# Modulated two-branch gated attention and feed-forward block with split-float matmuls

A Trainium2 kernel in Tile, and a series of changes to it. Each change is traced through the code, then its result is given.

The kernel modulates the input into high and low parts `hT` and multiplies by weights split the same way, with `mm3` adding three matmuls per product into one PSUM tile. A first loop over `order` mixes gate products with query and key/value groups, and `side_step` issues the queued post-processing between them. Attention then runs unit by unit on score tiles of `ps2`, which reuses the eight banks of `ps1`, and the feed-forward part forms seven half-width products whose results are scaled by a gain as they are added to the output sums. TensorE does the products, ScalarE the table functions and copies, VectorE and GpSimd the elementwise work, and DMA queues move weights and spilled tiles. Tile derives the waits from reads and writes, and a slot passes to the next tile of its tag when all users of the former tile have finished.

## The inputs

The reference program's inputs, by name, type and shape:

~~~text
x: float32 [1, 1024, 1024]
c: float32 [1, 1024]
ctx: float32 [1, 256, 1024]
c_ctx: float32 [1024]
w_mod: float32 [1, 1024, 6144]
b_mod: float32 [1, 6144]
w_in: float32 [1, 1024, 3584]
b_in: float32 [1, 3584]
attn_sink: float32 [1, 8]
q_norm_g: float32 [1, 64]
k_norm_g: float32 [1, 64]
w_branch_a: float32 [1, 512, 1024]
w_branch_b: float32 [1, 512, 1024]
w_out: float32 [1, 1024, 1024]
ln1_g: float32 [1, 1024]
ln1_b: float32 [1, 1024]
w_up: float32 [1, 1024, 5632]
conv_w: float32 [1, 3, 5632]
conv_b: float32 [1, 5632]
w_down: float32 [1, 2816, 1024]
ln2_g: float32 [1, 1024]
ln2_b: float32 [1, 1024]
~~~

## The kernel

This version passes the check below. Parts that the changes do not touch are left out, as marked.

~~~python
from contextlib import ExitStack
import concourse.bass as bass
import concourse.tile as tile
from concourse import mybir
from concourse._compat import with_exitstack
F32 = mybir.dt.float32
R32 = mybir.dt.float32r
AF = mybir.ActivationFunctionType
ALU = mybir.AluOpType
AX = mybir.AxisListType
P = 128
D = 1024
T = 1024
NC = 256
KT = 8
NT = 8
HD = 64
NK = T + NC
PW = NK + HD
FF = 2816
NF = FF // P
GRID = 64
LN_EPS = 1e-5
QK_EPS = 1e-6
ALPHA = 2.0 ** 0.25
HALF = 512
FBIG = 3.0e38
POOL_LO = (1,), (2, 6)
PLAG = 3, 2
VL = 1
NXT = 17
LAG = 3, 3
FILL = (18, 25), (25, 31)
XPOS = 2
SPAN = 0.8, 0.85
# ... lines 36 to 38 left out
NCL = 3
S1 = 0, 1
KVB = 2
GORD = 3, 4, 4, 1, 4
PWB = 5
DAH = 3
D3AT = (7, 5), (7, 9), (4, 1), (4, 4), (4, 7), (4, 10), (5, 2)
NXS = 5
RAWB = 3
PSU = 6, 7, 2, 3, 4, 5, 0, 1
PSO = 4, 5, 0, 1, 7, 6, 2, 3
UE = "vector", "vector", "vector", "vector", "vector", "gpsimd", "gpsimd"
GAP = 1
NWARM = 5, 8
WRING = 4
LN1_S = slice(0, 512), slice(512, 768), slice(768, 1024)
VOFF = 0.0
VSPAN = 1.0
VSC = 0, 1
DNS = {u0 + 2 * n + (u0 == 22): (n, j0, j1) for u0, j0, j1 in ((18, 0, 4), (22, 4, 8), (26, 8, 11)) for n in range(3)}
# ... lines 59 to 65 left out
):
# ... lines 67 to 69 left out
    PSUM = bass.MemoryType.PSUM
    def split(src, hi, lo, hi_eng, lo_eng):
        if hi_eng is nc.scalar:
            nc.scalar.copy(hi, src)
        elif hi_eng is nc.gpsimd:
            nc.gpsimd.tensor_scalar(out=hi, in0=src, scalar1=1.0, scalar2=0.0, op0=ALU.mult, op1=ALU.add)
        else:
            hi_eng.tensor_copy(hi, src)
        lo_eng.tensor_tensor(out=lo, in0=src, in1=hi.bitcast(F32), op=ALU.subtract)
    def mm3(ps, a, b, start, stop, resumed=False):
        nc.tensor.matmul(ps, a[0], b[0], start=start, stop=False, skip_group_check=resumed)
        nc.tensor.matmul(ps, a[0], b[1], start=False, stop=False, skip_group_check=resumed)
        nc.tensor.matmul(ps, a[1], b[0], start=False, stop=stop, skip_group_check=resumed)
    const = ctx.enter_context(tc.tile_pool(name="const", bufs=1, side="left"))
    def ctile(shape, dt, name):
        return const.tile(shape, dt, tag=name, name=name)
    onec = ctile([P, 1], F32, "onec")
    sinkb = ctile([P, 8], F32, "sinkb")
    mhalf = ctile([P, 8], F32, "mhalf")
    identr = ctile([P, P], R32, "identr")
    identc = ctile([P, P + KT], F32, "ident")
    ident, negsink = identc[:, 0:P], identc[:, P:P + KT]
    modc = ctile([P, 48], F32, "modc")
    bmc = ctile([P, 48], F32, "bmc")
    modx = ctile([P, 16], F32, "modx")
    bgc = ctile([P, 16], F32, "bgc")
    ln1c = ctile([P, 16], F32, "ln1c")
    ln2c = ctile([P, 16], F32, "ln2c")
# ... lines 98 to 105 left out
    dpool = ctx.enter_context(tc.tile_pool(name="dpool", bufs=1, space=bass.MemoryType.DRAM))
    NH = NF // 2
    td = [dpool.tile([P, 4, HALF], F32, tag=f"td{j}", name=f"td{j}") for j in range(NH)]
    g2d = [dpool.tile([P, T], F32, tag=f"g2{j}", name=f"g2d{j}") for j in range(NH)]
    zd = [dpool.tile([P, T], F32, tag=f"zd{f}", name=f"zd{f}") for f in range(KT)]
    sgd = [dpool.tile([P, T], F32, tag=f"sg{f}", name=f"sgd{f}") for f in range(2 * KT)]
    hp = tc.alloc_tile_pool(name="hp", bufs=1, side="left", reuse_waits="tile")
    hfree = [(hp, f"H{n}") for n in range(19)]
    hslot = {}
    def ht(name, shape=(P, T), dt=F32):
        hslot[name] = pool, tag = hfree.pop(0)
        return pool.tile(list(shape), dt, tag=tag, name=name, bufs=1)
    def hput(*names):
        for n in names:
            hfree.append(hslot.pop(n))
    qp = tc.alloc_tile_pool(name="qp", bufs=1, side="right", reuse_waits="tile")
    maskr = qp.tile([P, 2, P], R32, tag="mask", name="maskr")
    ph1 = tc.alloc_tile_pool(name="ph1", bufs=1, side="right", reuse_waits="tile")
    ps1 = tc.alloc_tile_pool(name="ps1", bufs=8, space=PSUM, reuse_waits="tile")
    def acc_tile(name, dt=F32):
        return ps1.tile([P, 512], dt, tag="acc", name=name)
    ropet = ht("ropet", (P, 2, NT, HD))
    ropec, ropes = ropet[:, 0], ropet[:, 1]
    gcol = ph1.tile([P, 2, HD], F32, tag="gcol", name="gcol")
    def pw(name, shape=(P, 512), dt=F32):
        return ph1.tile(list(shape), dt, tag="pw", name=name, bufs=PWB)
    def raw(name):
        return ph1.tile([P, 512], F32, tag="raw", name=name, bufs=RAWB)
    def wsplit(wr, nm, le="vector"):
        wh = ph1.tile([P, 512], R32, tag="wp", name=f"wh{nm}", bufs=8)
        wl = ph1.tile([P, 512], R32, tag="wp", name=f"wl{nm}", bufs=8)
        split(wr, wh, wl, nc.scalar, getattr(nc, le))
        return wh, wl
    def bias_tile(src, nm):
        b = ph1.tile([P, 512], F32, tag="bias", name=nm, bufs=2)
        nc.sync.dma_start(b, src.partition_broadcast(P))
        return b
    hTp = tc.alloc_tile_pool(name="hTp", bufs=1, side="right", reuse_waits="tile")
    sc, scc = ht("sc"), ht("scc")
    rows = {}
    def spread_load(src, n, engs):
        rows[n] = ht(f"row{n}")
        hput(f"row{n}")
        for m, eng in enumerate(engs):
            w = P // len(engs)
            eng.dma_start(rows[n][m * w:(m + 1) * w], src.partition_broadcast(w))
    def tmp(name):
        t = ht(name)
        hput(name)
        return t
    def mod(w, row, bias, o):
        nc.vector.tensor_tensor_reduce(out=w, in0=w, in1=row, scale=1.0, scalar=bias, op0=ALU.mult, op1=ALU.add,
                                       accum_out=o)
    hT = []
    Q = {}
    st1 = {}
    def load_w(k):
        wr1[k] = wr = raw(f"wr{k}")
        nc.sync.dma_start(wr, w_qb[k])
    wr1 = {}
    def load1(k):
        wm = [tmp(f"wm{j}_{k}") for j in (0, 1)]
        x = tmp(f"xr{k}")
        for j in (1, 0):
            nc.sync.dma_start(wm[j], wmodT[j * 8 + k])
        load_w(k)
        for s in (slice(0, HALF), slice(HALF, T)) if k == 0 else (slice(0, T),):
            nc.sync.dma_start(x[:, s], xT[k][:, s])
        st1[k] = wm, x
    def product(j, k):
        col = j * 8 + k
        mod(st1[k][0][j], sc, bmc[:, col:col + 1], modc[:, col:col + 1])
    def modulate(k):
        last = k + 1 == KT
        lo, hi = slice(0, HALF), slice(HALF, T)
        def w_low():
            nc.vector.tensor_tensor(out=w0[-1][1], in0=wr1[k + 1], in1=w0[-1][0].bitcast(F32), op=ALU.subtract)
        hh = hTp.tile([P, T], R32, tag="hT", name=f"hh{k}", bufs=16)
        hl = hTp.tile([P, T], R32, tag="hT", name=f"hl{k}", bufs=16)
        a, b = modc[:, k:k + 1], modc[:, 8 + k:9 + k]
        x = st1[k][1]
        def high(*ss):
            for s in ss:
                nc.scalar.activation(hh[:, s], x[:, s], AF.Identity, bias=a, scale=b)
        def plain(*ss):
            for s in ss:
                nc.scalar.activation(x[:, s], x[:, s], AF.Identity, bias=a, scale=b)
        def low(*ss):
            for s in ss:
                nc.vector.tensor_tensor(out=hl[:, s], in0=x[:, s], in1=hh[:, s].bitcast(F32), op=ALU.subtract)
# ... lines 196 to 201 left out
        if not last:
            w0.append([ph1.tile([P, 512], R32, tag="wp", name=f"w{a}qb{k + 1}", bufs=8) for a in "hl"])
            nc.scalar.copy(w0[-1][0], wr1[k + 1])
            product(1, k + 1)
            if k:
# ... lines 207 to 209 left out
        low(*halves)
        if not last and k < 3:
            if k == 0:
                product(0, 1)
            w_low()
        hT.append((hh, hl))
    loads = ctx.enter_context(ExitStack())
    E = mybir.EngineType
# ... lines 218 to 220 left out
    nc.scalar.activation(sinkb[:, 0:1], onec, AF.Silu)
    load1(0)
    acc = [acc_tile(f"q1acc{t}") for t in range(NT)]
    def warm(n):
        for _ in range(NWARM[n]):
            nc.tensor.matmul(acc[5][:, 0:P], onesf, onesf, start=True, stop=True)
    warm(0)
    nc.scalar.activation(negsink, negsink, AF.Silu)
# ... lines 229 to 231 left out
    w0 = [[ph1.tile([P, 512], R32, tag="wp", name=f"w{a}qb0", bufs=8) for a in "hl"]]
    hs = slice(0, HALF), slice(HALF, T)
    for k in range(KT):
        nc.tensor.transpose(acc[6 + k // 4][:, k % 4 * P:(k % 4 + 1) * P], negsink[:, k:k + 1].to_broadcast([P, P]), ident)
    warm(1)
    for a in (0, 1):
        nc.scalar.copy(sc[:, hs[a]], acc[6 + a])
        mod(st1[0][0][1][:, hs[a]], acc[6 + a], modx[:, 0:1] if a else bmc[:, 8:9], modc[:, 8:9] if a else modx[:, 0:1])
    product(0, 0)
    split(wr1[0], *w0[0], nc.scalar, nc.vector)
    modulate(0)
    mtmp = pw("mtmp")
    for k in range(KT):
# ... lines 245 to 251 left out
        else:
            nc.scalar.activation(scc, rows[1], AF.Silu)
        h, w = hT[k], w0[k]
        ts = [slice(t * P, (t + 1) * P) for t in range(NT)]
        if k == KT - 1:
            for t, s in enumerate(ts):
                mm3(acc[t], (h[0][:, s], h[1][:, s]), w, False, True)
            continue
        g0, g1 = range(0, 4), range(4, 8)
# ... lines 261 to 273 left out
    def prepare():
        nc.vector.tensor_scalar(out=gcol[:, 0], in0=gcol[:, 0], scalar1=0.125, scalar2=None, op0=ALU.mult)
        nc.vector.tensor_copy(maskr.rearrange("p a b -> p (a b)"), mtmp[:, 0:2 * P])
        nc.vector.tensor_copy(identr, ident)
        nc.vector.tensor_scalar(out=negsink, in0=sinkb, scalar1=-1.0, scalar2=None, op0=ALU.mult)
    def bc(ap, H):
        return ap.unsqueeze(1).to_broadcast([P, H, HD])
# ... lines 281 to 299 left out
    def rms_square(x3, sq):
        nc.scalar.activation(sq.rearrange("p (h d) -> p h d", d=HD), x3, AF.Square)
    def rms_scale(x3, H, nm, sq, ss=None, late=False):
        if not late:
            rms_square(x3, sq)
        if ss is None:
            ss = ph1.tile([P, 8], F32, tag="ss", name=f"ss{nm}", bufs=4)[:, 0:H]
# ... lines 307 to 311 left out
    def rms_power(ss, H):
        nc.gpsimd.tensor_tensor(out=ss, in0=ss, in1=mhalf[:, 0:H], op=ALU.pow)
    def rms_apply(x3, H, ss):
        nc.vector.tensor_tensor(out=x3, in0=x3, in1=ss.unsqueeze(2).to_broadcast([P, H, HD]), op=ALU.mult)
    def q_evac(br, t, acc, bias):
        if t % 2 == 0:
            Q[br, t] = ht(f"Q{br}_{t}", (P, 2, 512))
# ... lines 319 to 324 left out
    def qtile(br, t):
        return Q[br, t - t % 2][:, t % 2]
    def qpost(br, t):
        q = qtile(br, t)
        q3 = q.rearrange("p (h d) -> p h d", d=HD)
        if br == 0:
            def r0():
                rope(nc.gpsimd if t % 3 == 2 else nc.vector, q, q, 8, ropec[:, t], ropes[:, t], f"q0_{t}")
            return [r0]
        st = {}
        def s1():
            st["tb"] = ph1.tile([P, 2, HD], F32, tag="tb", name=f"tbq{t}", bufs=4)
            gfold(st["tb"], 0, t, nc.gpsimd)
            rms_square(q3, sqq[0][:, t % 2])
        def s1b():
            rms_scale(q3, 8, f"q{t}", sqq[0][:, t % 2], pqs[:, t], True)
            if t == NT - 1:
                sqq.clear()
                hput("sqq")
        def s1c():
            rms_power(pqs[:, t], 8)
            nc.gpsimd.tensor_scalar(out=nqs[:, t], in0=pqs[:, t], scalar1=-1.0, scalar2=0.0, op0=ALU.mult, op1=ALU.add)
        def s2():
            tb = st["tb"]
            rope(nc.gpsimd if t % 3 == 2 else nc.vector, q, q, 8, tb[:, 0], tb[:, 1], f"q1_{t}")
        return [s1, s1b, s1c, s2]
# ... lines 351 to 353 left out
    KL, KC, VT = [], [], []
    def kv_alloc():
        KL.extend(ht(f"KL{h}", dt=R32) for h in range(4))
        KC.append(ht("KC", (P, 4, NC), R32))
        VT.extend(ht(f"VT{t}", (P, 2, 4, P), R32) for t in range(5))
    def kv_post(t, kv):
        st = {}
        kb = kv[:, 128:256].rearrange("p (h d) -> p h d", d=HD)
        def s1():
            vt = VT[t // 2][:, t % 2]
            v3 = kv[:, 256:512].rearrange("p (h d) -> p h d", d=HD)
            nc.scalar.copy(vt[:, :, 0:HD], v3)
            tp = pw(f"ktp{t}")
            st["tp"] = tp = [tp[:, n * P:(n + 1) * P] for n in range(4)]
            st["ss"] = rms_scale(kb, 2, f"k{t}", tp[3])
            if t < NT:
                st["tb"] = ph1.tile([P, 2, HD], F32, tag="tb", name=f"tbk{t}", bufs=4)
# ... lines 371 to 373 left out
        def s2():
# ... lines 375 to 379 left out
            else:
                nc.gpsimd.tensor_tensor(out=kb, in0=kb, in1=bc(gcol[:, 1], 2), op=ALU.mult)
            st["ks"] = ks = pw(f"ks{t}", (P, 4, P), R32)
            k3 = kv[:, 0:256].rearrange("p (h d) -> p h d", d=HD)
            split(k3, ks[:, :, 0:HD], ks[:, :, HD:P], nc.vector, nc.vector)
        def s3():
            ks = st["ks"]
            tr = acc_tile(f"ktr{t}", R32).rearrange("p (h q) -> p h q", h=4)
            for h in range(4):
                nc.tensor.transpose(tr[:, h], ks[:, h], identr)
            if t < NT:
                for h in range(4):
                    (nc.vector.tensor_copy if t == NT - 1 else nc.scalar.copy)(KL[h][:, t * P:(t + 1) * P], tr[:, h])
            else:
                nc.scalar.copy(KC[0][:, :, (t - NT) * P:(t - NT + 1) * P], tr)
        return [s1] + [lambda: None] * GAP + [s2, s3]
    data = mybir.DependencyInfo(mybir.DependencyClass.Sync, mybir.DependencyReason.DATA)
    class Unit:
        def __init__(self, br, i, g):
            self.br, self.i, self.g = br, i, g
            self.id = f"{br}_{i}_{g}"
            if br == 1:
                self.k0, self.w, self.nc_ = 0, T, 2
                self.kt = list(range(10))
            else:
                w = [j for j in (i - 1, i, i + 1) if 0 <= j < NT]
                self.k0, self.w, self.nc_ = w[0] * P, len(w) * P, 1
                self.kt = w + [8, 9]
            self.n = br * 2 * NT + i * 2 + g
        def qprep(self, mk=None):
            nm = self.id
            q3 = qtile(self.br, self.i)[:, self.g * 256:(self.g + 1) * 256].rearrange("p (h d) -> p h d", d=HD)
            qs = qp.tile([P, 4, P], R32, tag="qs", name=f"qs{nm}", bufs=2)
            split(q3, qs[:, :, 0:HD], qs[:, :, HD:P], nc.gpsimd, nc.gpsimd)
            tr = (mk or pt_tile)(f"qtr{nm}", R32)
            for h in range(4):
                nc.tensor.transpose(tr[:, h * P:(h + 1) * P], qs[:, h], identr)
            q1 = qp.tile([P, 512], R32, tag="q1", name=f"q1{nm}", bufs=2)
            q2 = qp.tile([P, 512], R32, tag="q2", name=f"q2{nm}", bufs=2)
            nc.scalar.copy(q1, tr)
            nc.sync.dma_start(q2[0:HD].bitcast(F32), q1[HD:P].bitcast(F32))
            nc.sync.dma_start(q2[HD:P].bitcast(F32), q1[0:HD].bitcast(F32))
            self.q = q1, q2
        def qk(self, o, h, ks, stop=True):
            hs = slice(h * P, (h + 1) * P)
            nc.tensor.matmul(o, self.q[0][:, hs], ks, start=True, stop=False)
            nc.tensor.matmul(o, self.q[1][:, hs], ks, start=False, stop=stop)
        def begin(self):
            self.nm = small(f"nm_{self.id}", (P, 4))
            self.sm = small(f"sm_{self.id}", (P, 4))
            self.other = negsink[:, self.g * 4:self.g * 4 + 4]
        def qscale(self, t):
            return t[:, self.i, self.g * 4:self.g * 4 + 4]
        def lat(self, h):
            kh = self.br * 2 + self.g
            s = None if self.w == 256 and h in S1 else s_tile(f"s{self.id}_{h}")
            if s is None:
                s = pt_tile(f"s{self.id}_{h}")
                self.qk(s[:, 0:256], h, KL[kh][:, self.k0:self.k0 + 256], False)
                if self.i == 0:
                    nc.tensor.matmul(s[:, 128:256], identr, maskr[:, 1], start=False, stop=True)
                else:
                    nc.tensor.matmul(s[:, 0:128], identr, maskr[:, 0], start=False, stop=True)
                self.qk(s[:, 256:512], h, KC[0][:, kh])
                o = s
# ... lines 445 to 448 left out
            else:
                w = self.w
                l = s[:, 512 - w:512]
                self.qk(l, h, KL[kh][:, self.k0:self.k0 + w], False)
                if w == 384:
                    nc.tensor.matmul(l.rearrange("p (a b) -> p a b", b=P)[:, 0::2, :], identr, maskr,
                                     start=False, stop=True)
                elif self.i == 0:
                    nc.tensor.matmul(l[:, 128:256], identr, maskr[:, 1], start=False, stop=True)
                else:
                    nc.tensor.matmul(l[:, 0:128], identr, maskr[:, 0], start=False, stop=True)
                self.qk(s[:, 512:512 + NC], h, KC[0][:, kh])
                o = s[:, 512 - w:512 + NC]
            hs = slice(h, h + 1)
            if self.br:
                row, out = self.p[:, h, 0:NK], self.p[:, h, 0:T]
# ... lines 465 to 485 left out
        def norm(self):
            nc.vector.reciprocal(self.sm, self.sm)
        def rows(self):
            tr = pt_tile(f"str{self.id}")
            nc.tensor.transpose(tr[0:4, 0:P], self.sm, ident)
            self.rb = att.tile([P, 2, P], F32, tag="rb", name=f"rb{self.id}", bufs=2)
# ... lines 492 to 496 left out
            dn = dpool.tile([4, P], F32, tag=f"dn{self.id}", name=f"dn{self.id}")
# ... lines 498 to 514 left out
        def value_steps(self):
# ... lines 516 to 519 left out
            def tr_step(n):
                tr = pt_tile(f"ptr{nm}_{n}", R32)
                for h in range(4):
                    i = nc.tensor.transpose(tr[:, h * P:(h + 1) * P], self.bits[:, h, n * P:(n + 1) * P], identr)
                    tc.add_manual_dep(i.ins, self.owner, data, reason="the row's words are read under another type")
                tr = tr.bitcast(F32)
                hi = att.tile([P, 512], R32, tag="pth", name=f"pth{nm}_{n}", bufs=5)
                lo = att.tile([P, 512], R32, tag="ptl", name=f"ptl{nm}_{n}", bufs=5)
# ... lines 528 to 537 left out
            def av_step(n):
                first = self.left == len(kt)
                self.left -= 1
                if first:
                    self.av = ps2.tile([P, 512], F32, tag="av", name=f"av{nm}")
# ... lines 543 to 546 left out
            def out_step():
                av = self.av
                up = att.tile([HD, 512], F32, tag="up", name=f"up{nm}", bufs=1)
                ot = att.tile([P, 2, P], F32, tag="ot", name=f"ot{nm}", bufs=1)
# ... lines 551 to 582 left out
    def wd_sums(n, j0, j1):
        def a(r, c):
            return w_dn[c * NH + j0:c * NH + j1][:, :, 4 * r:4 * r + 4].rearrange("n p f q -> p n (f q)")
        def put(key, src, *more):
            tag = tokens.pop()
            t = dpool.tile([P, j1 - j0, HALF], F32, tag=tag, name=f"sd{key}_{j0}")
# ... lines 589 to 605 left out
    def fetch_raw():
        while raws[0] < len(rawq) and raws[0] - raws[1] < RAWB:
            gi, k, a = key = rawq[raws[0]]
            raws[0] += 1
            if gi == "g":
                wr = raw(f"wg{k}_{a}")
                nc.sync.dma_start(wr.rearrange("p (a b) -> p a b", b=P), w_g[k][:, 4 * a:4 * a + 4])
                rawt[key] = wr, None
                continue
            nm, src, tiles = groups[gi]
            wr, cx = raw(f"w{nm}{k}"), None
            nc.sync.dma_start(wr, src[k])
            if NT in tiles:
                cx = ph1.tile([P, NC], F32, tag="cx", name=f"cx{k}", bufs=2)
                nc.sync.dma_start(cx, ctxT[k])
            rawt[key] = wr, cx
    def prefetch(gi, k):
# ... lines 623 to 637 left out
        if cx is not None:
            nc.scalar.activation(cx, cx, AF.Identity, bias=modx[:, k:k + 1], scale=modx[:, 8 + k:9 + k])
            c = [ph1.tile([P, NC], R32, tag="ch", name=f"c{a}{k}", bufs=4) for a in "hl"]
            split(cx, *c, nc.vector, nc.vector)
# ... lines 642 to 648 left out
    def fetch():
        n = len(fetched)
        if n < total:
            pool, tag = wring[n % WRING]
            w = pool.tile([P, T], F32, tag=tag, name=f"wml{n}", bufs=1)
            nc.sync.dma_start(w, wmodT[late[n][0]])
            fetched.append(w)
    def mods(us):
        span[0] += us
        while done[0] < min(int(total * span[0] / span[1] + 0.01), total):
            col, row, o = late[done[0]]
            fetch()
            mod(fetched[done[0]], row, bmc[:, col:col + 1], o)
            done[0] += 1
            if done[0] == total:
                hput("sc", "scc")
                hfree.extend(wring + sring)
                kv_alloc()
    sgp = [None]
    negb = lnx[:, 31:32]
    def gate(f, hf):
        ps = acc_tile(f"g{f}_{hf}")
        s = slice(hf * HALF, (hf + 1) * HALF)
        for k in range(KT):
            h, l = ready["g", f][k // 4]
            n = slice(k % 4 * P, (k % 4 + 1) * P)
            mm3(ps, (h[:, n], l[:, n]), (hT[k][0][:, s], hT[k][1][:, s]), k == 0, k == KT - 1)
        if done[0] < total:
            if hf == 0:
                pool, tag = sring[f % 2]
                sgp[0] = pool.tile([P, 2, HALF], F32, tag=tag, name=f"sg{f}", bufs=1)
            sg = sgp[0][:, hf]
        else:
            sg = ph1.tile([P, HALF], F32, tag="sg", name=f"sg{f}_{hf}", bufs=2)
        if f + 1 < 2 * KT:
            nc.scalar.activation(sg, ps, AF.Sigmoid, bias=bgc[:, f:f + 1])
            nc.scalar.dma_start(sgd[f][:, s], sg)
        else:
            nc.scalar.activation(sg, ps, AF.Exp, bias=negb, scale=-1.0)
            nc.gpsimd.tensor_scalar(out=sg, in0=sg, scalar1=1.0, scalar2=1.0, op0=ALU.mult, op1=ALU.add)
            nc.vector.reciprocal(sg, sg)
            nc.sync.dma_start(sgd[f][:, s], sg)
    queue = [qpost(1, t) for t in range(NT)]
    gates = list(range(2 * KT))
    flight = []
    slow = [True]
    turn = [0]
    def side_step():
        turn[0] += 1
        n = 0 if slow[0] and turn[0] % 2 else 1
        run = flight + queue[:n]
        del queue[:n]
        flight.clear()
        for t in run:
            t.pop(0)()
            if t:
                flight.append(t)
    order = []
    for gi, n in zip((2, 3, 0, 1, None), GORD):
# ... lines 708 to 715 left out
    bias_qa = bias_tile(b_qa, "bias_qa")
    ahead = [2 if gi in (0, 2, 3) else 4 for gi, _ in order]
    span[1] = sum(6 * KT if gi == "g" else 1.5 * len(groups[gi][2])
                  for gi, _ in order[:order.index((0, KT - 1)) + 1])
    nxt = 0
    for n, (gi, k) in enumerate(order):
# ... lines 722 to 724 left out
        if gi != "g":
            fetch_raw()
        while nxt < len(order) and sum(ahead[n:nxt + 1]) <= 8:
            prefetch(*order[nxt])
            nxt += 1
        if gi == "g":
            for hf in (0, 1):
                gate(k, hf)
                mods(3 * KT)
                if not turn[0]:
                    prepare()
                    nc.vector.tensor_scalar(out=bias_qa, in0=bias_qa, scalar1=0.125, scalar2=None, op0=ALU.mult)
                    nc.vector.tensor_scalar(out=negb, in0=bgc[:, 2 * KT - 1:2 * KT], scalar1=-1.0, scalar2=None,
                                            op0=ALU.mult)
                side_step()
                if hf == 0:
                    fetch_raw()
            continue
        nm, src, tiles = groups[gi]
        if k == 0:
            acc = {t: acc_tile(f"acc{nm}{t}") for t in tiles}
            slow[0] = gi > 1
        w, c = ready.pop((gi, k))
        for t in tiles:
            if t < NT:
                s = slice(t * P, (t + 1) * P)
                a = hT[k][0][:, s], hT[k][1][:, s]
            else:
                s = slice((t - NT) * P, (t - NT + 1) * P)
                a = c[0][:, s], c[1][:, s]
            mm3(acc[t], a, w, k == 0, k == KT - 1)
        mods(1.5 * len(tiles))
        if k == KT - 1:
            for t in sorted(tiles, key=lambda t: (t < NT, t)):
                if gi < 2:
                    kv = ph1.tile([P, 512], F32, tag="kv", name=f"kv{t}", bufs=KVB)
                    nc.vector.tensor_tensor(out=kv, in0=acc[t], in1=bias_kv, op=ALU.add)
                    queue.append(kv_post(t, kv))
                else:
                    q_evac(0, t, acc[t], bias_qa)
                    queue.append(qpost(0, t))
            if gi == 0:
                queue += [[lambda u=u: units[u].qprep(acc_tile)] for u in (0, 1)]
            if gi == 1:
                side_step()
        elif not slow[0] or k % 2:
            side_step()
    while queue or flight:
        side_step()
    hput("ropet")
    hTp.release()
    ph1.release()
    ps1.release()
    opool = tc.alloc_tile_pool(name="opool", bufs=1, side="left", reuse_waits="tile")
    O = {}
    def otile(br, hf, hl, g):
        key = br, hf, hl, g
        if key not in O:
            O[key] = opool.tile([P, 2, HALF], R32, tag="O", name="O%d%d%d%d" % key, bufs=12)
        return O[key]
    att = tc.alloc_tile_pool(name="att", bufs=1, side="right", reuse_waits="tile")
    ps2 = tc.alloc_tile_pool(name="ps2", bufs=1, space=PSUM, reuse_waits="tile")
    def pt_tile(name, dt=F32):
        return ps2.tile([P, 512], dt, tag="pt", name=name, bufs=3)
    def s_tile(name):
        return ps2.tile([P, T], F32, tag="s", name=name, bufs=2)
    def s_half(name):
        return s_tile(name)[:, 0:HALF]
    def p_tile(u, name, dt=F32):
        return att.tile([P, 4, PW], dt, tag=f"p{u.n % 2}", name=name, bufs=1)
    side = ht("side", (P, 2, 512))
    turn = [0]
    def side_tile():
        turn[0] ^= 1
        return side[:, turn[0]]
    def small(name, shape):
        return att.tile(list(shape), F32, tag=name.split("_")[0], name=name,
                        bufs=4)
    avq = []
    clk = [0]
    def av_issue(flush=False):
        while avq:
            u = avq[0][0]
# ... lines 808 to 816 left out
    def branch_steps(br, wsrc, halves, wpool, engs, f2s=range(4)):
        steps = []
        w = {}
        def ld(f, key):
            r = wpool.tile([P, 4, P], F32, tag="wraw", name=f"rwb{br}_{key}", bufs=2)
# ... lines 822 to 825 left out
            else:
                h, l = (wpool.tile([P, 4, P], R32, tag=f"w{a}", name=f"{a}wb{br}_{key}", bufs=1) for a in "hl")
# ... lines 828 to 842 left out
        for n, f in enumerate(fs):
# ... lines 844 to 846 left out
            if n + 1 + br < len(fs):
                steps.append(lambda f=fs[n + 1 + br]: ld(f, f"{f}_{halves[0]}"))
        return steps
    def done(br, i, g):
        if g and i % 2:
            hput(f"Q{br}_{i - 1}")
        if g and i == NT - 1:
            hput(f"KL{br * 2}", f"KL{br * 2 + 1}")
    fill = []
    nu = len(units)
    vq = []
    for u in range(nu + 1):
        vs, fs = [], []
        while vq and (vq[0] <= u - VL or vq[0] >= 16 or u >= 17):
            vs += units[vq.pop(0)].value_steps()
        ss = []
        if u < nu:
            ss = units[u].score_steps()
            if u + 2 < nu:
                ss.append(units[u + 2].qprep)
        if u == 31:
            first = branch_steps(1, w_b, (0, 1), att, (nc.gpsimd, nc.gpsimd), (0,))
            first[0]()
        for hf, (u0, u1) in enumerate(FILL):
            if u == u0:
# ... lines 872 to 875 left out
        if u < nu:
            ss = [units[u].context] + ss
        seq = []
        for lst, of, sp in ((ss, 0.0, SPAN[u >= 17]), (vs, VOFF, VSPAN), (fs, 0.0, 1.0)):
            for n, st_ in enumerate(lst):
                seq.append((of + sp * (n + 0.5) / len(lst), st_))
        for _, st_ in sorted(seq, key=lambda e: e[0]):
            st_()
        while adds:
            t, m = adds.pop(0)
            nc.gpsimd.dma_start(t, m, accum_op=ALU.add)
        if u in DNS:
            wd_sums(*DNS[u])
        if u < nu:
            vq.append(u)
            done(units[u].br, units[u].i, units[u].g)
    av_issue(True)
    nc.sync.dma_start(cvw, conv)
    nc.sync.dma_start(cvb, convb)
    hput("KC", "side", *[f"VT{t}" for t in range(5)])
    def weight(src, nm, n=8, tag="w", he=None, le=None, rtag="raw"):
        if rtag:
            r = post.tile([P, 8, P], F32, tag=rtag, name=f"r{nm}", bufs=3)[:, 0:n]
# ... lines 899 to 904 left out
        else:
            pool = wq if tag == "w" else post
            h, l = (pool.tile([P, 8, P], R32, tag=tag, name=f"{a}{nm}", bufs=4)[:, 0:n] for a in "hl")
        split(r, h, l, he or nc.gpsimd, le or nc.gpsimd)
        return h, l
    wb = {}
    with tc.manual_schedule(engines={mybir.EngineType.DVE, mybir.EngineType.Activation}):
        first[1]()
        wb[1] = weight(w_b[1], "wb1", 8, tag=None, he=nc.gpsimd, le=nc.vector, rtag=None)
        for n in (3, 2, 4):
            first[n]()
    ps2.release()
    att.release()
    qp.release()
    hput("wf1")
    za = tc.alloc_tile_pool(name="za", bufs=1, side="right", reuse_waits="tile")
    wq = tc.alloc_tile_pool(name="wq", bufs=1, side="right", reuse_waits="tile")
    ps3 = tc.alloc_tile_pool(name="ps3", bufs=1, space=PSUM, reuse_waits="tile")
    hfree += [(za, f"Z{n}") for n in range(16)]
    def tm(name, dt=F32, w=T):
        return post.tile([P, w], dt, tag="m", name=name, bufs=4)
    def big(name):
        return ps3.tile([P, T], F32, tag="big", name=name, bufs=3)
    def sml(name, w=512):
        return ps3.tile([P, w], F32, tag="sml", name=name, bufs=2)
    def hsl(hf):
        return slice(hf * HALF, (hf + 1) * HALF)
    def gemm(ps, w, a, n, halves=(0, 1)):
        for k in range(n):
            for hf in halves:
                s = hsl(hf)
                mm3(ps[:, s], (w[0][:, k], w[1][:, k]), (a[k][0][:, s], a[k][1][:, s]), k == 0, k == n - 1)
    mrg = []
    zt_ = {}
    def zv(f, s):
        hf = s.start // HALF
        return zt_[f % 4, hf][:, f // 4, s.start - hf * HALF:s.stop - hf * HALF]
# ... lines 942 to 984 left out
    post = tc.alloc_tile_pool(name="post", bufs=1, side="left", reuse_waits="tile")
# ... lines 986 to 990 left out
    def tiny(name):
        return post.tile([P, 8], F32, tag="tiny", name=name, bufs=6)
    sqs = []
    def ln_flush():
        while sqs:
            sqs.pop(0)()
    def ln_add(zf, zs, zq, s, first, nm, qe, se):
        w = s.stop - s.start
        ln_flush()
# ... lines 1000 to 1017 left out
    def drain(keep=0):
        while len(pend) > keep:
            pend.pop(0)[1]()
            clock[0] = 0.0
    def ln_steps(zs, zq, s, nm, emit, first, gap, gap2, each, pm=2, order=range(KT)):
# ... lines 1023 to 1047 left out
        def cast():
# ... lines 1049 to 1054 left out
            mean = post.tile([P, HALF], F32, tag="mrs", name=f"mb{nm}", bufs=2)[:, 0:w]
# ... lines 1056 to 1068 left out
    zs, zq = tm("zs1"), tm("zq1")
    def wout_z(f, s, ps, first):
        nc.vector.scalar_tensor_tensor(out=zv(f, s), in0=ps, scalar=modc[:, 16 + f:17 + f], in1=zv(f, s),
                                       op0=ALU.mult, op1=ALU.add)
        ln_add(zv(f, s), zs, zq, s, first, f"a{f}_{s.start}", nc.vector,
               nc.vector if s.start else nc.gpsimd)
    tp = {}
    def affine(o, f, src):
        nc.scalar.activation(o, src, AF.Identity, bias=lnx[:, 8 + f:9 + f], scale=lnx[:, f:f + 1])
    def residual(o, f, src):
        nc.scalar.activation(o, src, AF.Identity, bias=lnx[:, 24 + f:25 + f], scale=lnx[:, 16 + f:17 + f])
    def sub(e, o, a, b, op=ALU.subtract):
        e.tensor_tensor(out=o, in0=a, in1=b, op=op)
# ... lines 1082 to 1112 left out
        def parts(a, e):
            for p in "hl":
                tp[a + p, k] = ht(f"T{a}{p}_{k}", (P, 2, HALF), R32)
            nc.scalar.copy(tp[a + "h", k], st[a])
            sub(e, tp[a + "l", k], st[a], tp[a + "h", k].bitcast(F32))
        def s1():
            st["13"] = t = tm(f"t13_{k}").rearrange("p (a q) -> p a q", a=2)
            sub(nc.vector, t[:, 1], b12, b11)
            sub(nc.gpsimd, t[:, 0], b22, b12)
        def s2():
            st["24"] = t = tm(f"t24_{k}").rearrange("p (a q) -> p a q", a=2)
            sub(nc.vector, t[:, 1], b22, st["13"][:, 1])
            sub(nc.gpsimd if k % 2 else nc.vector, t[:, 0], b21, t[:, 1])
            hput(f"z{k}_0", f"v{k}")
        return [s1, s2, lambda: parts("13", nc.vector), lambda: parts("24", nc.vector)]
    def opnd(name, k):
        if name[0] == "B":
            t = tp["B", k + 4 * (name[1] == "2"), int(name[2]) - 1]
            return t[:, 0], t[:, 1]
        a, n = {"T3": ("13", 0), "T1": ("13", 1), "T4": ("24", 0), "T2": ("24", 1)}[name]
        return tp[a + "h", k][:, n], tp[a + "l", k][:, n]
    def mm_ticked(o, w, a, s, n=KT):
        for k in range(n):
            mm3(o, (w[0][:, k], w[1][:, k]), (a[k][0][:, s], a[k][1][:, s]), k == 0, k == n - 1)
            tick((s.stop - s.start) / 0.8)
    npair = [0]
    upw = {}
    def ring(name, shape, dt=R32, which=None):
        pool, tag = ((wq, "w"), (post, "wd"))[npair[0] % 2 if which is None else which]
        npair[0] += which is None
        return pool.tile(list(shape), dt, tag=tag, name=name, bufs=4)
    def wring(src, nm, n=8, le=None, which=None):
        r = post.tile([P, 8, P], F32, tag="raw", name=f"r{nm}", bufs=3)[:, 0:n]
        nc.sync.dma_start(r, src)
        h, l = (ring(f"{a}{nm}", (P, 8, P), which=which)[:, 0:n] for a in "hl")
        split(r, h, l, nc.scalar, le or (nc.gpsimd if npair[0] % 4 else nc.vector))
        return h, l
    def up_weights(j, gv, which=None):
        upw[j, gv] = wring(w_up[2 * j + gv], f"wu{gv}_{j}", le=nc.vector, which=which)
    def y_pair(f, s, first=False):
        w = s.stop - s.start
        ps = big(f"y{f}_{s.start}_{w}")
# ... lines 1155 to 1158 left out
    def ln1(si):
        return ln_steps(zs, zq, LN1_S[si], f"a{si}", emit1, LN1_F[si], *LN1_D[si], order=(0, 4, 1, 5, 2, 6, 3, 7))
# ... lines 1161 to 1191 left out
    def dload(p, k, mk):
        w, g = dsrc(p, k)
        n = nraw[0] % (3 + len(xs))
        nraw[0] += 1
        pool, tag, bufs = (post, "raw", 3) if n < 3 else (*xs[n - 3], 1)
        r = pool.tile([P, 2, HALF], F32, tag=tag, name=f"rd{p}_{k}", bufs=bufs)
        o = r[:, 0]
        nc.sync.dma_start(o.rearrange("p (a b) -> p a b", b=P) if len(w.shape) == 3 else o, w)
        nc.sync.dma_start(r[:, 1], g)
        if p == 2:
            nc.gpsimd.dma_start(td[k][:, 2], r[:, 1], accum_op=ALU.add)
        h, l = (mk(f"{a}d{p}_{k}", (P, 2, HALF), R32) for a in "hl")
        split(r, h, l, nc.scalar, nc.vector)
        return h, l
    nraw = [0]
# ... lines 1207 to 1209 left out
    def dnext():
        if len(dq) < DAH and dseq:
            dq.append(dload(*dseq.pop(0), ring))
    prods = {"A11": "B11", "S2": "T2", "S1": "T1", "S3": "T3", "A12": "B21", "S4": "B22", "A22": "T4"}
    wsrc, wtile, wraw = {}, {}, {}
    ups = {}
    def conv3(t, u, c):
        nc.scalar.activation(t, u, AF.Identity, bias=cvb[:, c:c + 1], scale=cvw[:, c, 1:2])
        nc.vector.scalar_tensor_tensor(out=t[:, 1:T], in0=u[:, 0:T - 1], scalar=cvw[:, c, 0:1], in1=t[:, 1:T],
                                       op0=ALU.mult, op1=ALU.add)
        nc.vector.scalar_tensor_tensor(out=t[:, 0:T - 1], in0=u[:, 1:T], scalar=cvw[:, c, 2:3],
                                       in1=t[:, 0:T - 1], op0=ALU.mult, op1=ALU.add)
    def twice(a, n=2):
        return a.unsqueeze(1).to_broadcast([P, n, HALF])
    def gated(j, tg, tv):
        lo, hi = tg[:, 0:HALF], tg[:, HALF:T]
# ... lines 1226 to 1254 left out
    def conv_in(j, gv):
        if gv == 0:
            hslot[f"c0_{j}"] = pool, tag = cs[j % 2]
            t = pool.tile([P, T], F32, tag=tag, name=f"c0_{j}", bufs=1)
# ... lines 1259 to 1286 left out
    MAN = {mybir.EngineType.DVE, mybir.EngineType.Activation, mybir.EngineType.Pool}
# ... lines 1288 to 1315 left out
    ps3 = tc.alloc_tile_pool(name="ps3u", bufs=1, space=PSUM, reuse_waits="tile")
    ubanks = list(PSU)
    def bank(name):
        n = ubanks.pop(0)
        ubanks.append(n)
        return ps3.tile([P, HALF], F32, tag=f"u{n}", name=name)
    for n in range(8):
        ps3.tile([P, HALF], F32, tag=f"u{n}", name=f"u{n}")
    def wload(j):
        wraw[j] = [post.tile([P, 8, P], F32, tag="raw", name=f"ru{gv}_{j}", bufs=3) for gv in (0, 1)]
# ... lines 1326 to 1338 left out
    def pairs(j, *names):
        for n in names:
# ... lines 1341 to 1344 left out
            t = wtile[j, n] = pool.tile([P, 2, HALF], R32, tag=tag, name=f"w{n}_{j}", bufs=4)
# ... lines 1346 to 1352 left out
    def add(o, p, q, e=nc.vector):
        e.tensor_tensor(out=o, in0=p, in1=q, op=ALU.add)
    lohalf, hihalf = slice(0, HALF), slice(HALF, T)
    def up_tile(j):
# ... lines 1357 to 1361 left out
        tg = pool.tile([P, T], F32, tag=tag, name=f"tg{j}", bufs=1)
# ... lines 1363 to 1404 left out
    def gain(f, neg):
        return (nmod if neg else modc[:, 40:48])[:, f:f + 1]
    def accum(f, s, src, neg):
        nc.vector.scalar_tensor_tensor(out=zv(f, s), in0=src, scalar=gain(f, neg), in1=zv(f, s),
                                       op0=ALU.mult, op1=ALU.add)
    def accum_affine(f, s, src, neg):
        t = tm(f"ya{f}", w=HALF)
        nc.scalar.activation(t, src, AF.Identity, bias=lnx[:, 24 + f:25 + f], scale=gain(f, neg))
        nc.vector.scalar_tensor_tensor(out=zv(f, s), in0=zv(f, s), scalar=lnx[:, 16 + f:17 + f], in1=t,
                                       op0=ALU.mult, op1=ALU.add)
    ps3.release()
    ps4 = tc.alloc_tile_pool(name="ps4", bufs=1, space=PSUM, reuse_waits="tile")
    banks = list(PSO)
    def sml(name, w=512):
        n = banks.pop(0)
        banks.append(n)
        return ps4.tile([P, w], F32, tag=f"r{n}", name=name)
    for n in range(8):
        ps4.tile([P, 512], F32, tag=f"r{n}", name=f"r{n}")
    sides = [banks[0:4], banks[4:8]]
    nside = [0]
    d3, evict, after = [], [], []
    h0, h1 = hsl(0), hsl(1)
    def product(p):
        tags = sides[nside[0] % 2]
        nside[0] += 1
        acc = [ps4.tile([P, HALF], F32, tag=f"r{n}", name=f"p{p}_{f}") for f, n in enumerate(tags)]
        for k in range(NH):
            dnext()
            dnext()
            if (p, k) in D3AT:
                d3.append(dload(3, len(d3), ht))
            if evict and (k % 2 or p == 5):
                evict.pop(0)()
            if not evict and after:
                after.pop()()
            h, l = dq.pop(0)
            for f in range(4):
                c = slice(f * P, (f + 1) * P)
                mm3(acc[f], (h[:, 0, c], l[:, 0, c]), (h[:, 1], l[:, 1]), k == 0, k == NH - 1)
                tick(HALF / 0.8)
        return acc
    nmod = post.tile([P, 8], F32, tag="nmod", name="nmod")
    nc.vector.tensor_scalar(out=nmod, in0=modc[:, 40:48], scalar1=-1.0, scalar2=None, op0=ALU.mult)
    hfree[:] = hfree[7:] + hfree[:7]
    xs += [hfree.pop(0) for _ in range(NXS)]
    lnr = ht("lnr", (P, 2, HALF)), ht("lnr2", (P, 2, HALF))
    for k in range(4):
# ... lines 1453 to 1458 left out
    zs2, zq2 = tm("zs2"), tm("zq2")
    def sums(f, s, first):
        ln_add(zv(f, s), zs2, zq2, s, first, f"b{f}_{s.start}", nc.vector,
               nc.vector if s.start else nc.gpsimd)
    for p in (1, 6, 2, 7, 4, 5):
# ... lines 1464 to 1470 left out
        if p == 5:
            banks[:] = sides[nside[0] % 2 ^ 1]
        acc = product(p)
        def ev(f, o, p=p):
            if p == 1:
                nc.scalar.copy(u2[f], o)
            elif p == 6:
                accum(f, h0, u2[f], False)
                nc.vector.tensor_tensor(out=u2[f], in0=u2[f], in1=o, op=ALU.subtract)
            elif p == 2:
# ... lines 1481 to 1504 left out
    NE = 4
    grow = post.tile([P, HALF], F32, tag="grow", name="grow")
    rows = {}
    def rbank(t, a):
        n = ((yb[0], yb[1], ab[2], ab[3]), (yb[2], ab[0]), (yb[3], ab[1]))[a]
        rows[t, a] = ps4.tile([P, HALF], F32, tag=f"r{n[t % len(n)]}", name=f"rw{a}_{t}")
        return rows[t, a]
    def last_mm(t, ks):
        q = slice(t * P, (t + 1) * P)
        if (t, 0) not in rows:
# ... lines 1515 to 1525 left out
    def finish_rows(t):
        end = t == NE - 1
        bs = post.tile([P, 2, 6], F32, tag="bs", name=f"bs{t}", bufs=2)
        mv = post.tile([P, 2], F32, tag="mvr", name=f"mvr{t}", bufs=2)
        rs = post.tile([P, 1], F32, tag="rsr", name=f"rsr{t}", bufs=2)
# ... lines 1531 to 1552 left out
    gps = ps4.tile([P, HALF], F32, tag=f"r{yb[2]}", name="gps")
# ... lines 1554 to 1579 left out
    def A(a):
        return np.ascontiguousarray(a)
# ... lines 1582 to 1591 left out
    def col(v):
        return np.asarray(v).reshape(-1, P).T
    def tiles(w):
        k, n = w.shape
        return w.reshape(k // P, P, n // P, P).transpose(2, 1, 0, 3)
    def pair(w):
        t = tiles(w)
        return t.reshape(4, 2, P, 4, P).transpose(0, 2, 1, 3, 4).reshape(4, P, 8, P)
# ... lines 1600 to 1653 left out
def kernel(**inputs):
# ... lines 1655 to 1660 left out
    for name, a in _arrange(inputs).items():
        arrays[f"in_{name}_dram"] = a
        args[name] = nc.dram_tensor(f"in_{name}_dram", a.shape, _mybir.dt.from_np(a.dtype), kind="ExternalInput").ap()
    out = nc.dram_tensor("out_0_dram", (D * T,), _mybir.dt.float32, kind="ExternalOutput").ap()
# ... lines 1665 to 1669 left out
~~~

## The check

Each version is built for the chip and then run in the instruction-level simulator with its race detector on. The run must end, and the outputs must be finite and agree with the reference within bounds. A version can fail by a data race (a PSUM bank conflict among them), a semaphore race, a deadlock, NaN or inf, wrong values, a read of memory that it has not written, or a refusal by the build. The simulator fills memory that was never written with NaN and refuses most reads of bytes that still belong to an earlier tile. Tile gives a tile its slot at its first write; tiles of one tag take their slots in the order in which the code first writes them, while other ready work may be reordered; a deadlock over slots is found when the kernel is built.

## Change 1, to the kernel above

~~~diff
--- before.py
+++ after.py
@@ -765,8 +765,6 @@
                     queue.append(qpost(0, t))
             if gi == 0:
                 queue += [[lambda u=u: units[u].qprep(acc_tile)] for u in (0, 1)]
-            if gi == 1:
-                side_step()
         elif not slow[0] or k % 2:
             side_step()
     while queue or flight:
~~~

The change removes the extra `side_step()` call made after the second key/value group (`gi == 1`) is evacuated, leaving its queued steps to later calls. Two things are to be checked: whether the `acc`, `kv` and `pw` slots can still be granted in the order of first writes without a circular wait, and whether every `kv_post` step is still issued before a unit reads `KL`, `KC` or `VT`.

Group 1 sets `slow[0] = gi > 1` to False at `k == 0`, so each later `side_step()` runs what is in `flight` and takes one entry from `queue`, whatever `turn[0]` is. The list of steps keeps its order; only its place against later code moves. The `kv` adds (2 slots) still precede their posts, and the posts' `pw` tiles keep their sequence.

Only tag `acc` (8 slots) changes: a following gate tile may be written before a step's `ktr` tile. A gate needs `hT` and its weights, and one activation on ScalarE empties it. A `kv` slot is freed by the `split` in `s2`, which needs a `pw` slot and no bank. With `GAP` 1 the posts in flight hold one `ks` and two `tp` of 5 `pw` slots, so the next `ks` fits, `kv` frees, the add empties an `acc` bank, and no circle closes.

After the loop, `while queue or flight: side_step()` pops until both lists are empty. It stands before `ph1.release()` and the unit loop, so every write of `KL`, `KC` and `VT` precedes its readers, which wait on that data.

Verdict: it passes the check.

Result: the version passed the check.

## Change 2, to the kernel above

~~~diff
--- before.py
+++ after.py
@@ -1200,6 +1200,8 @@
         nc.sync.dma_start(r[:, 1], g)
         if p == 2:
             nc.gpsimd.dma_start(td[k][:, 2], r[:, 1], accum_op=ALU.add)
+        if p == 3:
+            nc.gpsimd.tensor_tensor(out=o, in0=o, in1=grow, op=ALU.mult)
         h, l = (mk(f"{a}d{p}_{k}", (P, 2, HALF), R32) for a in "hl")
         split(r, h, l, nc.scalar, nc.vector)
         return h, l
@@ -1446,6 +1448,11 @@
         return acc
     nmod = post.tile([P, 8], F32, tag="nmod", name="nmod")
     nc.vector.tensor_scalar(out=nmod, in0=modc[:, 40:48], scalar1=-1.0, scalar2=None, op0=ALU.mult)
+    grow = post.tile([P, HALF], F32, tag="grow", name="grow")
+    gps = ps4.tile([P, HALF], F32, tag=f"r{sides[1][3]}", name="gps")
+    for f in range(4):
+        nc.tensor.transpose(gps[:, f * P:(f + 1) * P], nmod[:, f:f + 1].to_broadcast([P, P]), ident)
+    nc.scalar.copy(grow, gps)
     hfree[:] = hfree[7:] + hfree[:7]
     xs += [hfree.pop(0) for _ in range(NXS)]
     lnr = ht("lnr", (P, 2, HALF)), ht("lnr2", (P, 2, HALF))
~~~

The change builds `grow` from `nmod` before the products, through a `gps` bank, and has `dload` multiply the weights of product 3 by it. Two things are to be checked: whether the gain and its sign enter product 3 exactly once on the way to the output, and whether the two `grow` tiles and the two `gps` tiles obtain their slots only after earlier users finish.

`nmod` is `modc[:, 40:48]` times -1.0, and the four transposes lay its first four columns along `gps`, so `grow` holds minus the gain of 512 features. The columns of `modc` are sums that `mod` accumulates from the inputs. In `dload`, `o = r[:, 0]` is the weight half; the new multiply comes after its DMA and before `split(r, h, l, nc.scalar, nc.vector)`, so both parts carry the factor. The seven `D3AT` entries load blocks 0 to 6 of product 3 during products 7, 4 and 5, before the lower `grow = post.tile(` rebinds the name.

The diff removes no factor. `last_mm`, `finish_rows` and the lower `grow` and `gps` lines stand as in the kernel whose output is right without this multiply. Product 3 therefore carries minus the gain once too often.

The slots hold: `sides[1]` is 7, 6, 2, 3, so the early `gps` is on `r3`, and product 6's tile there waits for `nc.scalar.copy(grow, gps)`. `post` has `bufs=1`, so the second `grow` waits for the multiplies. The run ends with finite, wrong values.

Verdict: it gives wrong values.

Result: the version gave wrong values.

~~~text
output 0 (1, 1024, 1024): relative error 1.127e-01 (under 2e-2 is asked for); farthest at (0, 543, 256): 1.3549065589904785 for -2.7505009174346924
~~~

## Change 3, to the kernel above

~~~diff
--- before.py
+++ after.py
@@ -680,14 +680,9 @@
             sg = sgp[0][:, hf]
         else:
             sg = ph1.tile([P, HALF], F32, tag="sg", name=f"sg{f}_{hf}", bufs=2)
-        if f + 1 < 2 * KT:
-            nc.scalar.activation(sg, ps, AF.Sigmoid, bias=bgc[:, f:f + 1])
-            nc.scalar.dma_start(sgd[f][:, s], sg)
-        else:
-            nc.scalar.activation(sg, ps, AF.Exp, bias=negb, scale=-1.0)
-            nc.gpsimd.tensor_scalar(out=sg, in0=sg, scalar1=1.0, scalar2=1.0, op0=ALU.mult, op1=ALU.add)
-            nc.vector.reciprocal(sg, sg)
-            nc.sync.dma_start(sgd[f][:, s], sg)
+        nc.scalar.activation(sg, ps, AF.Sigmoid, bias=bgc[:, f:f + 1])
+        nc.scalar.dma_start(sgd[f][:, s], sg)
+        return sg
     queue = [qpost(1, t) for t in range(NT)]
     gates = list(range(2 * KT))
     flight = []
~~~

The change evaluates the last gate with `AF.Sigmoid` and a scalar-queue DMA like the others, dropping its `Exp`, add and reciprocal sequence, and makes `gate` return `sg`. Two things are to be checked: whether `Sigmoid` with `bgc[:, f:f + 1]` gives the value that the `negb` sequence gave, and whether the `sg` slot stays held until the DMA into `sgd[f]` has read it.

The branch concerns f = 15 alone, the last of 16 columns of `bgc`. The old lines took `AF.Exp` of `ps` with `scale=-1.0` and `bias=negb`, where `negb` is `bgc[:, 2 * KT - 1:2 * KT]` times -1.0, giving exp(-(ps + b)). Adding 1.0 and taking the reciprocal gave 1/(1 + exp(-(ps + b))). By the Trainium skill page on ScalarE, an activation computes func(scale * in + bias), so `AF.Sigmoid` with `bias=bgc[:, f:f + 1]` is the same function of the same sum; its table is generated to 40 ULP. The other fifteen gates already use this line. `negb` is still written and merely loses its reader.

`sg` is written by the activation and read by `nc.scalar.dma_start(sgd[f][:, s], sg)`. Tile makes the DMA wait for that write, and frees a slot of tag `sg` (`bufs=2`), or of the `sring` tile, only after all accessors, the DMA's completion included. The copy is plain fp32 with no cast, which the scalar queue may issue. `return sg` hands back a Python name that the call `gate(k, hf)` drops, and a name neither holds nor frees a slot.

Verdict: it passes the check.

Result: the version passed the check.

## Change 4, to the kernel above

~~~diff
--- before.py
+++ after.py
@@ -729,13 +729,11 @@
             nxt += 1
         if gi == "g":
             for hf in (0, 1):
-                gate(k, hf)
+                last = gate(k, hf)
                 mods(3 * KT)
                 if not turn[0]:
                     prepare()
                     nc.vector.tensor_scalar(out=bias_qa, in0=bias_qa, scalar1=0.125, scalar2=None, op0=ALU.mult)
-                    nc.vector.tensor_scalar(out=negb, in0=bgc[:, 2 * KT - 1:2 * KT], scalar1=-1.0, scalar2=None,
-                                            op0=ALU.mult)
                 side_step()
                 if hf == 0:
                     fetch_raw()
~~~

The change stores the result of `gate(k, hf)` in `last` and removes the `tensor_scalar` that writes the negated gate bias into `negb`. Two things are to be checked: whether the name `last` and the value returned by `gate` leave the surrounding code unaffected, and whether `lnx[:, 31:32]` holds the negated bias at every remaining read of `negb`.

`gate` as printed ends with a DMA and has no `return`, so `last` is bound to None. Binding a Python name issues no instruction, and `modulate` sets its own local `last`. The first place is harmless.

`negb = lnx[:, 31:32]` is only a view. The deleted `tensor_scalar` filled that column with `bgc[:, 2 * KT - 1:2 * KT]` times -1.0 at the first gate, when `turn[0]` was still 0. `gate` itself is unchanged: for f = 15 the test `f + 1 < 2 * KT` is 16 < 16, so the else branch runs `nc.scalar.activation(sg, ps, AF.Exp, bias=negb, scale=-1.0)`, once per half. Column 31 otherwise serves as `lnx[:, 24 + f:25 + f]` at f = 7, a coefficient of the later normalisation, not a gate bias.

So at `gate(15, 0)` the activation reads one fp32 in each of 128 partitions of `lnx` that was given no bias. The simulator refuses this read of unwritten memory at the first half. A chip would be harmed too: leftover bytes would enter the exponent and corrupt the last gate.

Verdict: it reads memory that it has not written, or goes out of bounds.

Result: the version read memory that it had not written, or went out of bounds.

~~~text
RuntimeError: Attempt to read data for sbuf tensor lnx_69 (id: 17) accessed memory that's uninitialized
~~~
